# Differential-attention scores moved to split-precision F32R matmuls, with the hi/lo splitting of q and k woven into the mixer's task list and step loop

A Trainium2 kernel in raw Bass, reviewed for correctness before it was run.

## The reference

~~~python
import math
import jax, jax.numpy as jnp
from jax import lax
import numpy as np
D_MODEL = 1024
BATCH = 1
SEQ = 512
DEPTH = 2
CTX_LEN = 256
GRID_W = 64
N_MOD = 9
D_FF = 2816
POOL_WINDOWS = (2, 4, 8, 16)
POOL_GROUP = 64
POOL_WIDTH = POOL_GROUP * len(POOL_WINDOWS)
MLA_HEADS = 4
MLA_NOPE = 64
MLA_ROPE = 32
MLA_V = 64
MLA_Q_RANK = 384
MLA_KV_RANK = 256
MLA_WIDTH = MLA_HEADS * MLA_V
DIFF_HEADS = 4
DIFF_DIM = 64
DIFF_V = 2 * DIFF_DIM
DIFF_WIDTH = DIFF_HEADS * DIFF_V
MIX_WIDTH = POOL_WIDTH + MLA_WIDTH + DIFF_WIDTH
IN_POOL = POOL_WIDTH
IN_MLA = MLA_Q_RANK + MLA_KV_RANK + MLA_ROPE
IN_DIFF = 3 * DIFF_HEADS * 2 * DIFF_DIM
IN_WIDTH = IN_POOL + IN_MLA + IN_DIFF
ROPE_BASE = 10000.0
Q_BLOCK = 128
EPS = 1e-6
kernel_name = "hymba_pool_mla_diff_macaron"
F32 = jnp.float32
def _rmsnorm(x, g):
    xf = x.astype(F32)
    y = xf * lax.rsqrt(jnp.mean(xf * xf, axis=-1, keepdims=True) + EPS)
    return (y * g.astype(F32)).astype(x.dtype)
def _modulate(n, shift, scale):
    return n * (1.0 + scale) + shift
def _swiglu(x, w1, w3, w2):
    return (jax.nn.silu(x @ w1) * (x @ w3)) @ w2
def _axial_rope(n_tok, rot_dim):
    t = jnp.arange(n_tok)
    row = (t // GRID_W).astype(F32)
    col = (t % GRID_W).astype(F32)
    n_axis = rot_dim // 4
    inv = ROPE_BASE ** (-jnp.arange(n_axis, dtype=F32) / n_axis)
    ang = jnp.concatenate([row[:, None] * inv, col[:, None] * inv], axis=-1)
    return jnp.cos(ang), jnp.sin(ang)
def _rope(x, cos, sin):
    h = x.shape[-1] // 2
    x1 = x[..., :h].astype(F32)
    x2 = x[..., h:].astype(F32)
    c = cos[None, :, None, :]
    s = sin[None, :, None, :]
    return jnp.concatenate([x1 * c - x2 * s, x1 * s + x2 * c], axis=-1).astype(x.dtype)
def _window_mean(u, k, axis):
    n = u.shape[axis]
    lo = k // 2
    hi = k - 1 - lo
    csum = jnp.cumsum(u.astype(F32), axis=axis)
    pad = [(0, 0)] * u.ndim
    pad[axis] = (1, 0)
    pref = jnp.pad(csum, pad)
    idx = jnp.arange(n)
    start = jnp.clip(idx - lo, 0, n)
    end = jnp.clip(idx + hi + 1, 0, n)
    tot = jnp.take(pref, end, axis=axis) - jnp.take(pref, start, axis=axis)
    cnt_shape = [1] * u.ndim
    cnt_shape[axis] = n
    cnt = (end - start).astype(F32).reshape(cnt_shape)
    return (tot / cnt).astype(u.dtype)
def _pool_mixer(u, pool_w, pool_scale, rows):
    b, n, _ = u.shape
    outs = []
    for g, k in enumerate(POOL_WINDOWS):
        ug = u[..., g * POOL_GROUP:(g + 1) * POOL_GROUP]
        if rows is None:
            m = _window_mean(ug, k, 1)
        else:
            ug2 = ug.reshape(b, rows, GRID_W, POOL_GROUP)
            m = _window_mean(_window_mean(ug2, k, 1), k, 2).reshape(b, n, POOL_GROUP)
        outs.append((m - ug) @ pool_w[g])
    return jnp.concatenate(outs, axis=-1) * pool_scale
def _mla_qkv(u, q_norm, w_uq, kv_norm, w_ukv, rope):
    b, n, _ = u.shape
    c_q = _rmsnorm(u[..., :MLA_Q_RANK], q_norm)
    c_kv = _rmsnorm(u[..., MLA_Q_RANK:MLA_Q_RANK + MLA_KV_RANK], kv_norm)
    k_rope = u[..., MLA_Q_RANK + MLA_KV_RANK:][:, :, None, :]
    q = (c_q @ w_uq).reshape(b, n, MLA_HEADS, MLA_NOPE + MLA_ROPE)
    kv = (c_kv @ w_ukv).reshape(b, n, MLA_HEADS, MLA_NOPE + MLA_V)
    q_nope, q_rope = q[..., :MLA_NOPE], q[..., MLA_NOPE:]
    if rope is not None:
        q_rope = _rope(q_rope, *rope)
        k_rope = _rope(k_rope, *rope)
    q = jnp.concatenate([q_nope, q_rope], axis=-1)
    k = jnp.concatenate([kv[..., :MLA_NOPE], jnp.broadcast_to(k_rope, (b, n, MLA_HEADS, MLA_ROPE))], axis=-1)
    v = kv[..., MLA_NOPE:]
    return q, k, v
def _diff_qkv(u, rope):
    b, n, _ = u.shape
    hq = DIFF_HEADS * 2 * DIFF_DIM
    q = u[..., :hq].reshape(b, n, 2 * DIFF_HEADS, DIFF_DIM)
    k = u[..., hq:2 * hq].reshape(b, n, 2 * DIFF_HEADS, DIFF_DIM)
    v = u[..., 2 * hq:].reshape(b, n, DIFF_HEADS, DIFF_V)
    if rope is not None:
        q = _rope(q, *rope)
        k = _rope(k, *rope)
    return q[:, :, 0::2], q[:, :, 1::2], k[:, :, 0::2], k[:, :, 1::2], v
def _sdpa(q, k, v, scale):
    s = jnp.einsum('bqhd,bkhd->bhqk', q, k).astype(F32) * scale
    p = jax.nn.softmax(s, axis=-1).astype(v.dtype)
    return jnp.einsum('bhqk,bkhd->bqhd', p, v)
def _diff_sdpa(q1, q2, k1, k2, v, scale, lam):
    p1 = jax.nn.softmax(jnp.einsum('bqhd,bkhd->bhqk', q1, k1).astype(F32) * scale, axis=-1)
    p2 = jax.nn.softmax(jnp.einsum('bqhd,bkhd->bhqk', q2, k2).astype(F32) * scale, axis=-1)
    return jnp.einsum('bhqk,bkhd->bqhd', (p1 - lam * p2).astype(v.dtype), v)
def _by_query_blocks(fn, qs):
    b, s = qs[0].shape[:2]
    nb = s // Q_BLOCK
    blocks = tuple(q.reshape(b, nb, Q_BLOCK, *q.shape[2:]).swapaxes(0, 1) for q in qs)
    out = lax.map(lambda qb: fn(*qb), blocks)
    return out.swapaxes(0, 1).reshape(b, s, *out.shape[3:])
def _diff_out(o, subln, lam_init):
    o = _rmsnorm(o, subln) * (1.0 - lam_init)
    return o.reshape(o.shape[0], o.shape[1], DIFF_WIDTH)
def _token_mixing(n_lat, n_ctx, w_in, w_out, pool_w, pool_scale, mla_q_norm, mla_w_uq, mla_kv_norm,
                  mla_w_ukv, diff_lambda, diff_subln, lam_init, rope_mla, rope_diff, rows, with_ctx):
    b, s, _ = n_lat.shape
    p_lat = n_lat @ w_in
    p_ctx = n_ctx @ w_in
    s1, s2 = IN_POOL, IN_POOL + IN_MLA
    a_lat = _pool_mixer(p_lat[..., :s1], pool_w, pool_scale, rows)
    qb, kb, vb = _mla_qkv(p_lat[..., s1:s2], mla_q_norm, mla_w_uq, mla_kv_norm, mla_w_ukv, rope_mla)
    qbc, kbc, vbc = _mla_qkv(p_ctx[..., s1:s2], mla_q_norm, mla_w_uq, mla_kv_norm, mla_w_ukv, None)
    kb_all = jnp.concatenate([kbc, kb], axis=1)
    vb_all = jnp.concatenate([vbc, vb], axis=1)
    scale_b = (MLA_NOPE + MLA_ROPE) ** -0.5
    b_lat = _by_query_blocks(lambda q: _sdpa(q, kb_all, vb_all, scale_b), (qb,))
    lq1, lk1, lq2, lk2 = diff_lambda.astype(F32)
    lam = jnp.exp(jnp.sum(lq1 * lk1)) - jnp.exp(jnp.sum(lq2 * lk2)) + lam_init
    q1, q2, k1, k2, vc = _diff_qkv(p_lat[..., s2:], rope_diff)
    q1c, q2c, k1c, k2c, vcc = _diff_qkv(p_ctx[..., s2:], None)
    k1_all = jnp.concatenate([k1c, k1], axis=1)
    k2_all = jnp.concatenate([k2c, k2], axis=1)
    vc_all = jnp.concatenate([vcc, vc], axis=1)
    scale_c = DIFF_DIM ** -0.5
    c_lat = _by_query_blocks(lambda a1, a2: _diff_sdpa(a1, a2, k1_all, k2_all, vc_all, scale_c, lam), (q1, q2))
    y_lat = jnp.concatenate([a_lat, b_lat.reshape(b, s, MLA_WIDTH), _diff_out(c_lat, diff_subln, lam_init)],
                            axis=-1) @ w_out
    if not with_ctx:
        return y_lat, None
    bc, lc, _ = n_ctx.shape
    a_ctx = _pool_mixer(p_ctx[..., :s1], pool_w, pool_scale, None)
    b_ctx = _sdpa(qbc, kbc, vbc, scale_b).reshape(bc, lc, MLA_WIDTH)
    c_ctx = _diff_out(_diff_sdpa(q1c, q2c, k1c, k2c, vcc, scale_c, lam), diff_subln, lam_init)
    y_ctx = jnp.concatenate([a_ctx, b_ctx, c_ctx], axis=-1) @ w_out
    return y_lat, y_ctx
def setup_inputs(seed: int = 0) -> dict:
    key = jax.random.key(seed)
    ks = iter(jax.random.split(key, 32))
    def nrm(shape, scale):
        return jax.random.normal(next(ks), shape, F32) * scale
    def gain(shape):
        return 1.0 + nrm(shape, 0.02)
    L = DEPTH
    return {
        "x": nrm((BATCH, SEQ, D_MODEL), 1.0),
        "c": nrm((BATCH, D_MODEL), 1.0),
        "ctx": nrm((BATCH, CTX_LEN, D_MODEL), 1.0),
        "c_ctx": nrm((D_MODEL,), 1.0),
        "w_mod": nrm((L, D_MODEL, N_MOD * D_MODEL), 0.5 * D_MODEL ** -0.5),
        "b_mod": nrm((L, N_MOD * D_MODEL), 0.01),
        "ffn1_norm": gain((L, D_MODEL)),
        "ffn1_w1": nrm((L, D_MODEL, D_FF), D_MODEL ** -0.5),
        "ffn1_w3": nrm((L, D_MODEL, D_FF), D_MODEL ** -0.5),
        "ffn1_w2": nrm((L, D_FF, D_MODEL), D_FF ** -0.5),
        "mix_norm": gain((L, D_MODEL)),
        "w_in": nrm((L, D_MODEL, IN_WIDTH), D_MODEL ** -0.5),
        "w_out": nrm((L, MIX_WIDTH, D_MODEL), MIX_WIDTH ** -0.5),
        "pool_w": nrm((L, len(POOL_WINDOWS), POOL_GROUP, POOL_GROUP), POOL_GROUP ** -0.5),
        "pool_scale": 1.0 + nrm((L, POOL_WIDTH), 0.1),
        "mla_q_norm": gain((L, MLA_Q_RANK)),
        "mla_w_uq": nrm((L, MLA_Q_RANK, MLA_HEADS * (MLA_NOPE + MLA_ROPE)), MLA_Q_RANK ** -0.5),
        "mla_kv_norm": gain((L, MLA_KV_RANK)),
        "mla_w_ukv": nrm((L, MLA_KV_RANK, MLA_HEADS * (MLA_NOPE + MLA_V)), MLA_KV_RANK ** -0.5),
        "diff_lambda": nrm((L, 4, DIFF_DIM), 0.1),
        "diff_subln": gain((L, DIFF_V)),
        "ffn2_norm": gain((L, D_MODEL)),
        "ffn2_w1": nrm((L, D_MODEL, D_FF), D_MODEL ** -0.5),
        "ffn2_w3": nrm((L, D_MODEL, D_FF), D_MODEL ** -0.5),
        "ffn2_w2": nrm((L, D_FF, D_MODEL), D_FF ** -0.5),
        "final_norm": gain((D_MODEL,)),
    }
def reference(x, c, ctx, c_ctx, w_mod, b_mod, ffn1_norm, ffn1_w1, ffn1_w3, ffn1_w2, mix_norm, w_in, w_out,
              pool_w, pool_scale, mla_q_norm, mla_w_uq, mla_kv_norm, mla_w_ukv, diff_lambda, diff_subln,
              ffn2_norm, ffn2_w1, ffn2_w3, ffn2_w2, final_norm):
    b, seq, d = x.shape
    rows = seq // GRID_W
    rope_mla = _axial_rope(seq, MLA_ROPE)
    rope_diff = _axial_rope(seq, DIFF_DIM)
    sc = jax.nn.silu(c)
    scc = jax.nn.silu(c_ctx)
    h, hc = x, ctx
    for i in range(DEPTH):
        last = i == DEPTH - 1
        m = jnp.split((sc @ w_mod[i] + b_mod[i])[:, None, :], N_MOD, axis=-1)
        mc = jnp.split((scc @ w_mod[i] + b_mod[i])[None, None, :], N_MOD, axis=-1)
        h = h + 0.5 * m[2] * _swiglu(_modulate(_rmsnorm(h, ffn1_norm[i]), m[0], m[1]),
                                     ffn1_w1[i], ffn1_w3[i], ffn1_w2[i])
        hc = hc + 0.5 * mc[2] * _swiglu(_modulate(_rmsnorm(hc, ffn1_norm[i]), mc[0], mc[1]),
                                        ffn1_w1[i], ffn1_w3[i], ffn1_w2[i])
        lam_init = 0.8 - 0.6 * math.exp(-0.3 * i)
        n_lat = _modulate(_rmsnorm(h, mix_norm[i]), m[3], m[4])
        n_ctx = _modulate(_rmsnorm(hc, mix_norm[i]), mc[3], mc[4])
        y, yc = _token_mixing(n_lat, n_ctx, w_in[i], w_out[i], pool_w[i], pool_scale[i], mla_q_norm[i],
                              mla_w_uq[i], mla_kv_norm[i], mla_w_ukv[i], diff_lambda[i], diff_subln[i],
                              lam_init, rope_mla, rope_diff, rows, not last)
        h = h + m[5] * y
        h = h + 0.5 * m[8] * _swiglu(_modulate(_rmsnorm(h, ffn2_norm[i]), m[6], m[7]),
                                     ffn2_w1[i], ffn2_w3[i], ffn2_w2[i])
        if not last:
            hc = hc + mc[5] * yc
            hc = hc + 0.5 * mc[8] * _swiglu(_modulate(_rmsnorm(hc, ffn2_norm[i]), mc[6], mc[7]),
                                            ffn2_w1[i], ffn2_w3[i], ffn2_w2[i])
    return _rmsnorm(h, final_norm)
_drawn_inputs = setup_inputs
def setup_inputs(seed=0):
    import zlib
    import numpy as np
    out = dict(_drawn_inputs(seed))
    spreads = {}
    factors = {'b_mod': 3.601,
     'ffn1_norm': 8.0,
     'mix_norm': 8.0,
     'pool_scale': 2.881,
     'mla_q_norm': 8.0,
     'mla_w_uq': 3.284,
     'mla_kv_norm': 8.0,
     'diff_lambda': 8.0,
     'diff_subln': 42.873,
     'ffn2_norm': 8.0,
     'final_norm': 7.956}
    for name, (base, spread) in spreads.items():
        noise = np.random.default_rng([zlib.crc32(name.encode()), seed]).standard_normal(out[name].shape)
        drawn = base * np.exp(spread * noise) if base else spread * noise
        out[name] = __import__('jax').numpy.asarray(drawn.astype(out[name].dtype))
    for name, factor in factors.items():
        out[name] = (out[name] * factor).astype(out[name].dtype)
    return out
~~~

## The kernel before

This version passed the check below.

Parts that the change does not touch are left out, as marked.

~~~python
import math
from contextlib import ExitStack
import numpy as np
import concourse.bass as bass
from concourse import mybir
P = 128
D, SEQ, CTX, DEPTH = 1024, 512, 256, 2
TOK = SEQ + CTX
BLK = 512
TAIL = 320
SHIFT_AT = TOK
GRID_W = 64
ROWS = SEQ // GRID_W
N_MOD = 9
D_FF = 2816
KD = D // P
N_COLS = KD * (BLK + TAIL)
FT = D_FF // P
GROUPS = 2
FG = FT // GROUPS
HEADS = 4
NOPE, ROPE, MV = 64, 32, 64
QR, KVR = 384, 256
DDIM = 64
DIFF_V = 2 * DDIM
IN_POOL = 256
IN_MLA = QR + KVR + ROPE
EPS = 1e-6
ROPE_BASE = 10000.0
WINDOWS = (2, 4, 8, 16)
PAD = 8
UNITS_MOD = N_MOD * KD
PRO_UNITS = 2 * KD
MOD_T = 2
MOD_W = MOD_T * P
MOD_CUT = 6
LAG = 4
T_POOL, T_Q, T_KV, T_KR, T_DQ, T_DK, T_DV, T_IN = 0, 2, 5, 7, 8, 12, 16, 20
M_POOL, M_MLA, M_DIFF = 0, 2, 4
SC_MLA = (NOPE + ROPE) ** -0.5
SC_DIFF = DDIM ** -0.5
LAM_INIT = [0.8 - 0.6 * math.exp(-0.3 * i) for i in range(DEPTH)]
G_FFN1, G_MIX, G_FFN2, G_POOL, G_QN, G_KVN, G_SUB, G_LAYER = 0, 8, 16, 24, 26, 29, 31, 32
G_FINAL = DEPTH * G_LAYER
G_ROWS = G_FINAL + KD
F32 = mybir.dt.float32
F32R = mybir.dt.float32r
ALU = mybir.AluOpType
ACT = mybir.ActivationFunctionType
AX = mybir.AxisListType
# ... lines 51 to 82 left out
def pairs_up(w):
    return starts_norm(w) and late_rows(w) or w["what"] == "out"
def ends_step(w):
    return w["what"] == "out" or w["what"].endswith("_down") and w["arg"] == GROUPS - 1
def steps_of(L):
    spans = [(0, SEQ, 0, TOK)] + ([(SEQ, CTX, SEQ, CTX)] if L < DEPTH - 1 else [])
    return [(2 * m + e, q0 + b * P, k0, nk) for m in range(HEADS // 2) for q0, nq, k0, nk in spans
            for b in range(nq // P) for e in range(2)]
def pieces_of(L):
    return [n for n, (h, at, k0, nk) in enumerate(steps_of(L)) if h % 2 and at // P % 2]
def halves(n):
    return [(a, min(512, n - a)) for a in range(0, n, 512)]
TASKS = [("pool", 0, "d"), ("pool", 1, "d"), ("v", 0, "a"), ("v", 1, "a"), ("rope", T_DQ, "d"), ("v", 2, "a"),
         ("rope", T_DK, "d"), ("v", 3, "a"), ("vm", 0, "a"), ("rope", T_DQ + 1, "d"), ("vm", 1, "a"),
         ("rope", T_DK + 1, "d"), ("vm", 2, "a"), ("kn", 0, "a"), ("rope", T_DQ + 2, "d"), ("kn", 1, "a"),
         ("rope", T_KR, "d"), ("uq", 2, "a"), ("rope", T_DK + 2, "d"), ("uq", 0, "a"), ("uq", 1, "a"),
         ("rope", T_DQ + 3, "d"), ("qrope", 0, "d"), ("v", 4, "a"), ("rope", T_DK + 3, "d"), ("v", 5, "a")]
def read_out(who, count):
    return sum(1 for task in TASKS[:count] if task[2] == who)
N_ACT, N_DVE = read_out("a", len(TASKS)), read_out("d", len(TASKS))
N_STEPS = [len(steps_of(i)) for i in range(DEPTH)]
N_PIECES = [len(pieces_of(i)) for i in range(DEPTH)]
N_SLOT = 4
IN_LATENT = 4
N_IN = sum(w["n"] for w in plan_sweeps() if w["layer"] == 0 and w["what"] == "in")
def units_before(w, what):
    return sum(v["n"] for v in plan_sweeps() if v["base"] < w["base"] and v["what"].endswith(what))
def mods_before(L):
    first = next(w["base"] for w in plan_sweeps() if w["layer"] == L and w["what"] == "in")
    return 2 + sum(1 for v in plan_sweeps() if v["base"] < first and mod_tile(v) is not None)
def late_rows(w):
    return w["base"] == 0 or w["what"] == "ffn2_up"
N_SMALL = 4 + 7 * DEPTH
N_COUNTS = ROWS + GRID_W + CTX
def build(nc, t, out):
    SWEEPS = plan_sweeps()
    with ExitStack() as stack:
        def sb(name, cols, dt=F32, parts=P):
            return stack.enter_context(nc.sbuf_tensor(name, [parts, cols], dt))
        def sem(name):
            return stack.enter_context(nc.semaphore(name))
        def overlay(*specs):
            with ExitStack() as s:
                return [s.enter_context(nc.sbuf_tensor(n, [P, c], dt)) for n, c, dt in specs]
# ... lines 127 to 132 left out
        fold = sb("fold", 32)
        mod = sb("mod", DEPTH * UNITS_MOD * 2)
        b_mod = sb("b_mod", DEPTH * UNITS_MOD)
        gains = sb("gains", G_ROWS)
        silu_c = sb("silu_c", KD * 2)
        scale_a = sb("scale_a", KD * 2)
        bias = [sb(f"bias{i}", 2) for i in range(2)]
        gate = sb("gate", KD * 2)
        neg_lam = sb("neg_lam", DEPTH)
        lam_sum = sb("lam_sum", 2 * DEPTH)
        lam_exp = sb("lam_exp", 2 * DEPTH)
        sub_gain = sb("sub_gain", DEPTH)
        eps_col = sb("eps_col", 1)
        pool_w = sb("pool_w_sb", 2 * P)
        neg_max = sb("neg_max", 3 * N_SLOT)
        exp_sum = sb("exp_sum", 3 * N_SLOT)
        inv_sum = sb("inv_sum", 3 * N_SLOT)
        sub_sum = sb("sub_sum", max(N_STEPS))
        rstd = sb("rstd", TOK)
        buf = [sb(f"buf{i}", TOK) for i in range(4)]
        act_buf, hid_buf, sq = buf[0], buf[1], buf[2:4]
        x_sum = buf[0]
        pool_c, pool_inv = buf[0][:, 0:SEQ], buf[1][:, 0:2 * N_COUNTS]
        rs_q, rs_kv = buf[2], buf[3]
        q_rot = buf[2]
        p_d, p_m = buf[2], buf[3]
        mod_w, mod_acc, *mod_part = overlay(("mod_w", KD * MOD_W, F32), ("mod_acc", 2 * MOD_W, F32),
                                            ("mod_part0", FG * 8 * MOD_T, F32), ("mod_part1", FG * 8 * MOD_T, F32))
        pool_a, pool_b = overlay(("pool_a", 2 * TOK, F32), ("pool_b", 2 * TOK, F32))
        v_tok = sb("v_tok", (TOK // P) * 512)
        sb("to_line", 160)
        pro_scale, = overlay(("pro_scale", KD * D, F32))
        (_, wq_n, wq_r, _, mla_x, wk_n, wk_v, cos_m, sin_m, _, cos_d, sin_d, perm_d, perm_m) = overlay(
            ("pool_rows_hi", 2 * TOK, F32), ("wq_n", 3 * 256, F32), ("wq_r", 3 * P, F32), ("rest_hi", 3 * P, F32),
            ("mla_x", 2 * TOK, F32), ("wk_n", 512, F32), ("wk_v", 512, F32), ("cos_m", SEQ, F32), ("sin_m", SEQ, F32),
            ("pool_rows_lo", 2 * TOK, F32), ("cos_d", SEQ, F32), ("sin_d", SEQ, F32), ("perm_d", P, F32),
            ("perm_m", P, F32))
        n_hi = sb("n_hi", N_COLS, F32R)
        n_lo = sb("n_lo", N_COLS, F32R)
        proj, v_mla = overlay(("proj", T_IN * TOK, F32), ("v_mla", (TOK // P) * 256, F32))
        x_tok, pro_shift, c_rows, rows, lam_row, silu_wide = overlay(
            ("x_tok", (TOK // P) * D, F32), ("pro_shift", KD * D, F32), ("c_rows", P, F32), ("rows", 3 * P, F32),
            ("lam_row", DEPTH * 4 * DDIM, F32), ("silu_wide", KD * 32, F32))
        mod_rows = [x_tok[:, m * D:(m + 1) * D] for m in range(2)]
        lam_prod = x_tok[:, 2 * D:2 * D + TOK]
        h_hi = sb("h_hi", FG * TOK, F32R)
        h_lo = sb("h_lo", FG * TOK, F32R)
        pt_d, squares, *pt_m = (proj[:, (T_DV + i) * TOK:(T_DV + i + 1) * TOK] for i in range(4))
        inv_rows = wk_n[:, 4 * MV:6 * MV]
        pair = [stack.enter_context(nc.psum_tensor(f"pair{i}", [P, 1024], F32)) for i in range(4)]
        raw_full = [sem(f"raw_full{s}") for s in range(2)]
        hi_ready = [sem(f"hi_ready{s}") for s in range(2)]
# ... lines 185 to 238 left out
        poolw_full = sem("poolw_full")
        counts_full = sem("counts_full")
        task_done = sem("task_done")
        out_act = sem("out_act")
        out_dve = sem("out_dve")
        pool_ready = sem("pool_ready")
        pool_chain = sem("pool_chain")
        s_ready = [sem(f"s_ready{s}") for s in range(3)]
        max_ready = [sem(f"max_ready{s}") for s in range(3)]
        exp_done = [sem(f"exp_done{s}") for s in range(3)]
        p_diff = sem("p_diff")
        inv_mla = sem("inv_mla")
        inv_turned = sem("inv_turned")
        t_diff = sem("t_diff")
        t_mla = sem("t_mla")
        pt_diff = sem("pt_diff")
        pt_mla = sem("pt_mla")
        pv_diff = sem("pv_diff")
        pv_mla = sem("pv_mla")
        o_diff = sem("o_diff")
        o_mla = sem("o_mla")
        mla_hi = sem("mla_hi")
        mla_out = sem("mla_out")
        sub_ready = sem("sub_ready")
        scaled = sem("scaled")
# ... lines 264 to 289 left out
        def width(w, s):
            return TOK if w["ctx"][s] else SEQ
        def tile(tensor, k, n=TOK, at=0):
            return tensor[:, bass.ds(k * TOK + at, n)]
        def blocks(n):
# ... lines 295 to 299 left out
        def shift_cols(part):
            return n_hi[:, KD * BLK:KD * BLK + KD * TAIL].rearrange("p (k c) -> p k c", c=TAIL)\
                [:, :, 256 + 2 * part:258 + 2 * part]
        def out_of(p, n):
            return [(0, SEQ, p[:, CTX:CTX + SEQ])] + [(SEQ, CTX, p[:, 0:CTX])] * (n == TOK)
        def norm_of(w):
            L = w["layer"]
            chunk, gain = {"ffn1_up": (0, G_FFN1), "in": (3, G_MIX), "ffn2_up": (6, G_FFN2)}[w["what"]]
            return mod_col(L, chunk), L * G_LAYER + gain
        def mla_q(h, n, at=0):
            return tile(proj, T_Q + h if h < 3 else T_KR, n, at)[0:NOPE + ROPE, :]
        def mla_k(h, n, at=0):
            return (tile(proj, T_KV + h, n, at) if h < 2 else tile(mla_x, h - 2, n, at))[0:NOPE + ROPE, :]
        def mod_col(L, chunk):
            return (L * UNITS_MOD + chunk * KD) * 2
        def slot(c, s):
            i = 2 * (c % N_SLOT) + s if s < 2 else 2 * N_SLOT + c % N_SLOT
            return slice(i, i + 1)
        def acc_mla(L, c):
            return pair[1][:, TOK:1024] if c < N_STEPS[L] - 1 else pair[2][:, P:3 * P]
        def acc_diff(L, c):
            return pair[0][:, TOK:TOK + P] if c < N_STEPS[L] - 1 else pair[2][:, 0:P]
        def task_pair(a):
            return pair[(a + 2) % 3]
        def o_diff_at(h, at, n=P):
            return tile(proj, T_DQ + h, n, at)
        def o_mla_at(h, at, n=P):
            return tile(proj, T_Q + h // 2 * 2, n, at)
        block = stack.enter_context(nc.Block())
        def as_rows(v):
            return v.rearrange("(r c) -> r c", c=P)
        @block.sync
        def _(sp):
# ... lines 333 to 364 left out
            for q, w in enumerate(SWEEPS):
# ... lines 366 to 391 left out
                if w["what"] == "in" and w["arg"] == 12:
                    L = w["layer"]
# ... lines 394 to 401 left out
                    for k in range(KVR // P):
                        sp.dma_start(wk_v[:, k * 256:(k + 1) * 256].rearrange("p (h c) -> p h c", h=HEADS),
                                     ukv[:, k, :, NOPE:NOPE + MV]).then_inc(wk_full, 16)
                        sp.dma_start(wk_n[:, k * 256:(k + 1) * 256].rearrange("p (h c) -> p h c", h=HEADS),
                                     ukv[:, k, :, 0:NOPE]).then_inc(wk_full, 16)
# ... lines 407 to 418 left out
        def _(pe):
# ... lines 420 to 497 left out
            def turn_diff(L, h, n):
                pe.wait_ge(scaled, L * HEADS + h + 1)
                if h >= 2:
                    pe.wait_ge(mix_ready, L * HEADS + h - 1)
                elif h == 1:
                    pe.wait_ge(mla_out, sum(N_PIECES[:L + 1]))
# ... lines 504 to 575 left out
            def out_pair(w):
# ... lines 577 to 582 left out
                pe.wait_ge(o_diff, st1 - 1)
                pe.wait_ge(out_dve, L * N_DVE + 1)
                row(w, 0, 0)
                values_mla(L, last)
                pe.wait_ge(out_dve, L * N_DVE + 2)
                row(w, 1, 0)
                open_slot(w, 0, 1, True)
# ... lines 590 to 597 left out
                for h in range(1, HEADS):
                    turn_diff(L, h, n)
                    pe.wait_ge(mix_ready, L * HEADS + h)
                    row(w, M_DIFF + h - 1, 0)
                    row(w, 2 + h, 1)
                pe.wait_ge(mix_ready, L * HEADS + HEADS)
                row(w, KD - 1, 0)
                for k in range(KD - 2, KD):
# ... lines 606 to 638 left out
            def mixer(L):
# ... lines 640 to 645 left out
                def task_start(a):
                    if a >= 3:
                        who = TASKS[a - 3][2]
                        freed, each = (out_act, N_ACT) if who == "a" else (out_dve, N_DVE)
                        pe.wait_ge(freed, L * each + read_out(who, a - 2))
                    elif a:
                        pe.wait_ge(pair_free[a - 1], w_last["base"] + w_last["n"])
                    return task_pair(a)
                for a, (what, arg, _) in enumerate(TASKS):
# ... lines 655 to 667 left out
                    if what == "qrope":
                        pe.wait_ge(out_act, L * N_ACT + read_out("a", TASKS.index(("uq", 2, "a")) + 1))
                    dst = task_start(a)
                    if what == "pool":
# ... lines 672 to 682 left out
                    elif what == "vm":
                        for e in range(2):
                            for k in range(2):
                                mm = pe.matmul(dst[:, e * 512:e * 512 + 256], tile(proj, T_KV + k, P, (2 * arg + e) * P),
                                               wk_v[:, k * 256:(k + 1) * 256], start=(k == 0), stop=(k == 1))
                    elif what == "kn":
                        for b, m in halves(TOK):
                            for k in range(2):
                                mm = pe.matmul(dst[:, b:b + m], wk_n[:, k * 256 + arg * P:k * 256 + (arg + 1) * P],
                                               tile(proj, T_KV + k, m, b), start=(k == 0), stop=(k == 1))
                    else:
                        for b, m in halves(nq_all):
                            for k in range(3):
                                lhs = (wq_n[:, k * 256 + arg * P:k * 256 + (arg + 1) * P] if arg < 2
                                       else wq_r[:, k * P:(k + 1) * P])
                                mm = pe.matmul(dst[:, b:b + m], lhs, tile(proj, T_Q + k, m, b),
                                               start=(k == 0), stop=(k == 2))
                    mm.then_inc(task_done, 1)
                pe.wait_ge(out_act, (L + 1) * N_ACT)
                pe.wait_ge(out_dve, (L + 1) * N_DVE - 1)
                steps = steps_of(L)
                n_steps, st0 = N_STEPS[L], sum(N_STEPS[:L])
                def scores_diff(c):
                    h, at, k0, nk = steps[c]
                    for s in range(2):
                        if st0 + c:
                            pe.wait_ge(exp_done[s], st0 + c)
                    for a, m in halves(nk):
                        if a and c >= 4:
                            pe.wait_ge(o_mla, st0 // 2 + c // 2 - 1)
                        if a and c >= 2:
                            pe.wait_ge(o_diff, st0 + c - 1)
                        for s in range(2):
                            rows_s = slice(DDIM * s, DDIM * (s + 1))
                            mm = pe.matmul(pair[s][:, a:a + m], tile(proj, T_DQ + h, P, at)[rows_s, :],
                                           tile(proj, T_DK + h, m, k0 + a)[rows_s, :], start=True, stop=True)
                            if a + m == nk:
                                mm.then_inc(s_ready[s], 1)
                def scores_mla(c):
                    h, at, k0, nk = steps[c]
                    if c == 0:
                        pe.wait_ge(out_dve, (L + 1) * N_DVE)
                        pe.wait_ge(krot_out, L + 1)
                    if st0 + c:
                        pe.wait_ge(exp_done[2], st0 + c)
                    for a, m in halves(nk):
                        mm = pe.matmul(pair[2][:, a:a + m], mla_q(h, P, at), mla_k(h, m, k0 + a), start=True, stop=True)
                    mm.then_inc(s_ready[2], 1)
                def transposes_diff(c):
                    pe.wait_ge(p_diff, st0 + c + 1)
# ... lines 733 to 795 left out
        def _(act):
# ... lines 797 to 816 left out
            for k in range(0, KD, 2):
                act.wait_ge(xt_done, k + 1)
                act.copy(tile(x, k), pair[0][:, 0:TOK]).then_inc(xt_out[0], 1)
            cnt = dict(x=0, sq=0, std=0, used=None, n=0, h=0, step=0, s=0, otmp=0, dhi=0)
            def split_hi(w, i, s, first):
                act.wait_ge(raw_full[s], (w["base"] + i + 1) * 16)
                if is_krope(w, s):
                    act.wait_ge(krope_full, 16 * (HEADS - 1) * (w["layer"] + 1))
                if not (first and w["base"] == 0):
                    act.wait_ge(unit_done[s], w["base"] + i)
                act.copy(hi_w[s][:, 0:w["kt"] * P], raw_w[s][:, 0:w["kt"] * P]).then_inc(hi_ready[s], 1)
            def latent_squares(L):
                for s in range(2):
# ... lines 830 to 866 left out
            def norm_x(w_cols, w):
                if w is not None:
# ... lines 869 to 881 left out
                    elif w["base"] == 0:
# ... lines 883 to 889 left out
                        act.wait_ge(mrow_done, 2)
                        act.copy(mod_rows[0], pair[2][:, :]).then_inc(mrow_out[0], 1)
                        act.wait_ge(mod_out, 2)
                        shift_high(w)
# ... lines 894 to 902 left out
            def finish(w, i, s):
                n, what = w["base"] + i + 1, w["what"]
                parts = list(enumerate(halves(width(w, s))))
                if what.endswith("_up"):
# ... lines 907 to 912 left out
                    else:
                        act.wait_ge(hid_ready, cnt["h"] + i + 1)
                        act.copy(tile(h_hi, i, width(w, 1)), hid_buf[:, 0:width(w, 1)]).then_inc(hhi_ready, 1)
                elif ends_step(w):
                    act.wait_ge(pair_free[s], n)
# ... lines 918 to 928 left out
            def sweep(q):
# ... lines 930 to 937 left out
                def between(i):
# ... lines 939 to 948 left out
                    finish(w, i, 0)
                if ends_step(w) or pairs_up(w) or w["what"] == "in" and w["arg"] == 12:
                    for i in range(1, w["n"]):
                        between(i)
                elif w["n"] > 1:
                    with act.Fori(1, w["n"]) as i:
                        between(i)
                if q + 1 < len(SWEEPS):
                    split_hi(SWEEPS[q + 1], 0, 0, True)
                if w["what"] != "out":
                    finish(w, w["n"] - 1, 1)
                if ends_step(w) and w["to"] is not None and not late_rows(w["to"]):
                    cnt["n"] += KD
                if w["what"].endswith("_up"):
                    cnt["h"] += FG
            def mixer(L):
                w_last = [w for w in SWEEPS if w["layer"] == L and w["what"] == "in"][-1]
                more = L < DEPTH - 1
                nq_all = TOK if more else SEQ
                split_hi(next(w for w in SWEEPS if w["layer"] == L and w["what"] == "out"), 0, 1, True)
                act.wait_ge(pool_ready, 2 * (L + 1))
                for a, (what, arg, who) in enumerate(TASKS):
                    if what == "pool":
                        act.wait_ge(task_done, L * len(TASKS) + a + 1)
                        g = L * G_LAYER + G_POOL + arg
                        act.activation(tile(n_hi, M_POOL + arg, nq_all), task_pair(a)[:, 0:nq_all], ACT.Identity,
                                       scale=gains[:, g:g + 1]).then_inc(pool_hi, 1)
                    if who != "a":
                        continue
                    last = {"kn": 1, "uq": 1}.get(what, arg) if arg < 2 else arg
                    act.wait_ge(task_done, L * len(TASKS) + TASKS.index((what, last, who)) + 1)
                    src = task_pair(a)
                    if what == "v":
                        ins = act.copy(v_tok[:, arg * 512:(arg + 1) * 512], src[:, 0:512])
                    elif what == "vm":
                        ins = act.copy(v_mla[:, arg * 512:(arg + 1) * 512].rearrange("p (e c) -> p e c", e=2),
                                       src[:, :].rearrange("p (e c) -> p e c", e=2)[:, :, 0:256])
                    elif what == "uq" and arg == 2:
                        ins = act.activation(q_rot[:, 0:nq_all], src[:, 0:nq_all], ACT.Identity, scale=SC_MLA)
                    else:
                        of, m = (mla_k, TOK) if what == "kn" else (mla_q, nq_all)
                        for e in range(2):
                            ins = act.activation(of(2 * arg + e, m)[0:NOPE, :], src[NOPE * e:NOPE * (e + 1), 0:m],
                                                 ACT.Identity, scale=SC_MLA if what == "uq" else 1.0)
                    ins.then_inc(out_act, 1)
                    if what == "uq" and arg == 2:
                        act.wait_ge(out_dve, L * N_DVE + read_out("d", TASKS.index(("rope", T_KR, "d")) + 1))
                        for h in range(HEADS):
                            ins = act.copy(mla_k(h, TOK)[NOPE:, :], tile(proj, T_KR)[NOPE:NOPE + ROPE, :])
                        ins.then_inc(krot_out, 1)
                steps, n_steps, st0 = steps_of(L), N_STEPS[L], sum(N_STEPS[:L])
                pieces = pieces_of(L)
                def exponential(c, s):
                    nk = steps[c][3]
                    act.wait_ge(max_ready[s], st0 + c + 1)
                    act.activation(buf[s if s < 2 else 3][:, 0:nk], pair[s][:, 0:nk], ACT.Exp, bias=neg_max[:, slot(c, s)],
                                   accum_out=exp_sum[:, slot(c, s)]).then_inc(exp_done[s], 1)
                def out_diff(c):
                    h, at, k0, nk = steps[c]
                    act.wait_ge(pv_diff, st0 + c + 1)
                    acc = acc_diff(L, c)
                    act.activation(o_diff_at(h, at), acc, ACT.Identity, scale=inv_sum[:, slot(c, 0)])
                    act.activation(squares[:, c % 6 * P:(c % 6 + 1) * P], acc, ACT.Square,
                                   scale=inv_sum[:, slot(c, 0)], accum_out=sub_sum[:, c:c + 1]).then_inc(o_diff, 1)
                def probabilities_mla(c):
                    nk = steps[c][3]
                    act.wait_ge(t_mla, st0 + c + 1)
                    if st0 + c > 1:
                        act.wait_ge(pv_mla, (st0 + c) // 2)
                    act.copy(pt_m[c % 2][:, 0:nk], pair[3][:, 0:nk]).then_inc(pt_mla, 1)
                def turn_inverse(c):
                    act.wait_ge(pv_mla, (st0 + c + 1) // 2)
                    if st0 + c > 1:
                        act.wait_ge(o_mla, (st0 + c) // 2)
                    act.copy(inv_rows, acc_mla(L, c)[:, P:2 * P]).then_inc(inv_turned, 1)
                def high_mla(c):
                    h, at, k0, nk = steps[c]
                    act.wait_ge(o_mla, (st0 + c + 1) // 2)
                    act.copy(tile(n_hi, M_MLA + h // 2, 2 * P, at - P), o_mla_at(h, at - P, 2 * P)).then_inc(mla_hi, 1)
                for c in range(n_steps + 1):
                    if c == 0:
                        act.wait_ge(out_dve, (L + 1) * N_DVE)
                    if c < n_steps:
                        exponential(c, 0)
                    if c - 3 in pieces:
                        high_mla(c - 3)
                    if c < n_steps:
                        exponential(c, 1)
                    if c:
                        out_diff(c - 1)
                    if c and c % 2 == 0:
                        probabilities_mla(c - 1)
                    if c < n_steps:
                        if c:
                            act.wait_ge(t_mla, st0 + c)
                        exponential(c, 2)
                    if c % 2:
                        if c >= 3:
                            turn_inverse(c - 2)
                        probabilities_mla(c - 1)
                act.wait_ge(o_diff, st0 + n_steps)
                act.activation(sub_sum[:, 0:n_steps], sub_sum[:, 0:n_steps], ACT.Ln, bias=eps_col[:, 0:1],
                               scale=1.0 / DIFF_V).then_inc(sub_ready, 1)
                act.wait_ge(sub_ready, 2 * L + 1)
                act.activation(sub_sum[:, 0:n_steps], sub_sum[:, 0:n_steps], ACT.Exp, scale=-0.5).then_inc(sub_ready, 1)
                turn_inverse(n_steps - 1)
                high_mla(n_steps - 1)
                for h in range(HEADS):
                    act.wait_ge(turned_diff, L * HEADS + h + 1)
                    act.activation(tile(n_hi, M_DIFF + h, nq_all), pair[3 - h % 2][:, 0:nq_all], ACT.Identity,
                                   scale=sub_gain[:, L:L + 1]).then_inc(mhi_ready, 1)
            for q, w in enumerate(SWEEPS):
                if starts_norm(w):
                    if q == 0:
# ... lines 1063 to 1074 left out
            for a in range(0, SEQ // P):
                act.wait_ge(fin_done, a + 1)
                act.copy(x_tok[:, a * D:(a + 1) * D], pair[a % 2][:, :]).then_inc(fin_out, 1)
        @block.vector
        def _(dve):
# ... lines 1080 to 1141 left out
            def shift_low(w):
                shift, _ = norm_of(w)
                dve.wait_ge(shift_hi, cnt["scale"])
                dve.tensor_tensor(shift_cols(1), mod[:, shift:shift + 2 * KD].rearrange("p (k e) -> p k e", e=2),
                                  shift_cols(0).bitcast(F32), ALU.subtract).then_inc(shift_ready, 1)
            def low(k, w_cols):
                dve.wait_ge(nhi_ready, cnt["n"] + k + 1)
# ... lines 1149 to 1250 left out
            def hid_low(w, i):
                m_all = width(w, 1)
                dve.wait_ge(hhi_ready, cnt["h"] + i + 1)
                dve.tensor_tensor(tile(h_lo, i, m_all), hid_buf[:, 0:m_all], tile(h_hi, i, m_all).bitcast(F32),
                                  ALU.subtract).then_inc(h_ready, 1)
            def mod_add(w, i, k0, k1, ahead=0):
                b = cnt["batch"] + i
                if k0 == 0:
# ... lines 1259 to 1293 left out
            def sweep(q):
# ... lines 1295 to 1346 left out
                if w["what"].endswith("_up"):
                    cnt["h"] += FG
                if ends_step(w) and w["to"] is not None and not late_rows(w["to"]):
                    cnt["n"] += KD
            def rotate(L, a, arg, nq_all):
                src = q_rot[:, 0:SEQ] if arg == T_Q else tile(proj, arg, SEQ)
                c, s = (cos_d, sin_d) if T_DQ <= arg < T_DV else (cos_m, sin_m)
                dve.wait_ge(task_done, L * len(TASKS) + a + 1)
                dve.wait_ge(out_dve, L * N_DVE + read_out("d", a))
                dve.tensor_tensor(buf[0][:, 0:SEQ], task_pair(a)[:, 0:SEQ], s[:, :], ALU.mult)
                link(dve.tensor_tensor(buf[1][:, 0:SEQ], src, c[:, :], ALU.mult))
                ins = dve.tensor_tensor(src, buf[0][:, 0:SEQ], buf[1][:, 0:SEQ], ALU.add)
                if arg == T_Q:
                    link(ins)
                    dve.wait_ge(krot_out, L + 1)
                    for h in range(HEADS):
                        ins = dve.tensor_copy(mla_q(h, nq_all)[NOPE:, :], q_rot[h * ROPE:(h + 1) * ROPE, 0:nq_all])
                ins.then_inc(out_dve, 1)
            def mixer(L):
                w_last = [w for w in SWEEPS if w["layer"] == L and w["what"] == "in"][-1]
                more = L < DEPTH - 1
                nq_all = TOK if more else SEQ
                for s in range(2):
                    dve.wait_ge(in_done[s], N_IN * (L + 1))
                split_lo(next(w for w in SWEEPS if w["layer"] == L and w["what"] == "out"), 0, 1)
                dve.wait_ge(pool_ready, 2 * (L + 1))
                for a, (what, arg, who) in enumerate(TASKS):
                    if what == "pool":
                        dve.wait_ge(pool_hi, 2 * L + arg + 1)
                        g = L * G_LAYER + G_POOL + arg
                        dve.scalar_tensor_tensor(out=tile(n_lo, M_POOL + arg, nq_all), in0=task_pair(a)[:, 0:nq_all],
                                                 scalar=gains[:, g:g + 1],
                                                 in1=tile(n_hi, M_POOL + arg, nq_all).bitcast(F32),
                                                 op0=ALU.mult, op1=ALU.subtract).then_inc(out_dve, 1)
                    if what == "qrope":
                        rotate(L, a, T_Q, nq_all)
                    if what == "rope":
                        if arg == T_DQ:
                            dve.wait_ge(tables_full, 16 * 3 * (L + 1))
                        if arg == T_KR:
                            dve.wait_ge(tabm_full, 16 * 3 * (L + 1))
                        rotate(L, a, arg, nq_all)
                steps, n_steps, st0 = steps_of(L), N_STEPS[L], sum(N_STEPS[:L])
                pieces, pc0 = pieces_of(L), sum(N_PIECES[:L])
                def maxima(c, s):
                    nk = steps[c][3]
                    dve.wait_ge(s_ready[s], st0 + c + 1)
                    dve.tensor_reduce(neg_max[:, slot(c, s)], pair[s][:, 0:nk], AX.X, ALU.max, negate=True)\
                       .then_inc(max_ready[s], 1)
                def combine_diff(c):
                    nk, i = steps[c][3], slot(c, 0).start
                    ratio = inv_sum[:, i + 1:i + 2]
                    for s in range(2):
                        dve.wait_ge(exp_done[s], st0 + c + 1)
                    link(dve.reciprocal(inv_sum[:, i:i + 2], exp_sum[:, i:i + 2]))
                    link(dve.tensor_scalar(ratio, ratio, exp_sum[:, i:i + 1], neg_lam[:, L:L + 1], ALU.mult, ALU.mult))
                    if st0 + c:
                        dve.wait_ge(t_diff, st0 + c)
                    dve.scalar_tensor_tensor(out=p_d[:, 0:nk], in0=buf[1][:, 0:nk], scalar=ratio, in1=buf[0][:, 0:nk],
                                             op0=ALU.mult, op1=ALU.add).then_inc(p_diff, 1)
                def inverse_mla(c):
# ... lines 1408 to 1429 left out
                        dve.tensor_copy(pt_d[:, 0:steps[c - 1][3]], pair[3][:, 0:steps[c - 1][3]]).then_inc(pt_diff, 1)
                    if c < n_steps:
                        maxima(c, 1)
                    if c:
                        inverse_mla(c - 1)
                    if c - 3 in pieces:
                        low_mla(c - 3)
                    if c < n_steps:
                        maxima(c, 2)
                        combine_diff(c)
                        if c % 2 and c >= 3:
                            scale_mla(c - 2)
                def scale_diff(h):
                    mine = [c for c in range(n_steps) if steps[c][0] == h]
                    for c in mine:
                        at = steps[c][1]
                        ins = dve.tensor_scalar(o_diff_at(h, at), o_diff_at(h, at), sub_sum[:, c:c + 1], None, ALU.mult)
                    ins.then_inc(scaled, 1)
                scale_mla(n_steps - 1)
                dve.wait_ge(sub_ready, 2 * (L + 1))
                for h in range(HEADS + 1):
                    if h < HEADS:
                        scale_diff(h)
                    if h == 0:
                        low_mla(n_steps - 1)
                    else:
                        dve.wait_ge(mhi_ready, L * HEADS + h)
                        dve.scalar_tensor_tensor(out=tile(n_lo, M_DIFF + h - 1, nq_all), in0=pair[2 + h % 2][:, 0:nq_all],
                                                 scalar=sub_gain[:, L:L + 1],
                                                 in1=tile(n_hi, M_DIFF + h - 1, nq_all).bitcast(F32),
                                                 op0=ALU.mult, op1=ALU.subtract).then_inc(mix_ready, 1)
            for q, w in enumerate(SWEEPS):
                L = w["layer"]
# ... lines 1463 to 1474 left out
        def _(pool):
# ... lines 1476 to 1491 left out
            wide = GRID_W + 2 * PAD
            def grid_rows(tensor, parts, lo, hi):
                return tensor[parts, lo * GRID_W:hi * GRID_W]
            def grid_cols(tensor, parts, lo, hi):
                return tensor[parts, 0:ROWS * wide].rearrange("p (r c) -> p r c", r=ROWS)[:, :, lo:hi]
            def line(tensor, parts, lo, hi):
                return tensor[parts, lo:hi]
            def as_grid(ap):
# ... lines 1500 to 1536 left out
_INS = ["x", "c", "ctx", "c_ctx", "w_mod", "b_mod", "ffn1_norm", "ffn1_w1", "ffn1_w3", "ffn1_w2", "mix_norm", "w_in",
# ... lines 1538 to 1560 left out
def kernel(**inputs):
# ... lines 1562 to 1569 left out
    tensors = {n.removeprefix("in_"): nc.dram_tensor(n, a.shape, mybir.dt.from_np(a.dtype), kind="ExternalInput").ap()
               for n, a in arrays.items()}
    out = nc.dram_tensor("out", (1, SEQ, D), F32, kind="ExternalOutput").ap()
# ... lines 1573 to 1576 left out
~~~

## The change

The differential-attention q and k tiles are split into an F32R high part and an F32R residual, so that each score tile is built from three F32R products (hi·hi, hi·lo, lo·hi) instead of full F32 matmuls. The scalar engine copies out the high parts and the vector engine subtracts them in place to leave the residuals. Heads 0 and 1 are split during the projection tasks, and heads 2 and 3 during the first odd steps of the attention loop. Space that is idle at that time (`n_lo` tiles 4 to 7, two pool tiles, `rstd`, and part of `n_hi`) holds the high parts, and `dqk_hi` and `dqk_lo` order the hand-overs.

~~~diff
--- before.py
+++ after.py
@@ -98,8 +98,9 @@
          ("rope", T_KR, "d"), ("uq", 2, "a"), ("rope", T_DK + 2, "d"), ("uq", 0, "a"), ("uq", 1, "a"),
          ("rope", T_DQ + 3, "d"), ("qrope", 0, "d"), ("v", 4, "a"), ("rope", T_DK + 3, "d"), ("v", 5, "a")]
 def read_out(who, count):
     return sum(1 for task in TASKS[:count] if task[2] == who)
+DQK_AFTER = [("v", 3), ("vm", 0), ("vm", 1), ("vm", 2)]
 N_ACT, N_DVE = read_out("a", len(TASKS)), read_out("d", len(TASKS))
 N_STEPS = [len(steps_of(i)) for i in range(DEPTH)]
 N_PIECES = [len(pieces_of(i)) for i in range(DEPTH)]
 N_SLOT = 4
@@ -147,8 +148,9 @@
         neg_max = sb("neg_max", 3 * N_SLOT)
         exp_sum = sb("exp_sum", 3 * N_SLOT)
         inv_sum = sb("inv_sum", 3 * N_SLOT)
         sub_sum = sb("sub_sum", max(N_STEPS))
+        rstd_r, = overlay(("rstd_r", TOK, F32R))
         rstd = sb("rstd", TOK)
         buf = [sb(f"buf{i}", TOK) for i in range(4)]
         act_buf, hid_buf, sq = buf[0], buf[1], buf[2:4]
         x_sum = buf[0]
@@ -168,8 +170,9 @@
             ("pool_rows_lo", 2 * TOK, F32), ("cos_d", SEQ, F32), ("sin_d", SEQ, F32), ("perm_d", P, F32),
             ("perm_m", P, F32))
         n_hi = sb("n_hi", N_COLS, F32R)
         n_lo = sb("n_lo", N_COLS, F32R)
+        proj_r, = overlay(("proj_r", T_IN * TOK, F32R))
         proj, v_mla = overlay(("proj", T_IN * TOK, F32), ("v_mla", (TOK // P) * 256, F32))
         x_tok, pro_shift, c_rows, rows, lam_row, silu_wide = overlay(
             ("x_tok", (TOK // P) * D, F32), ("pro_shift", KD * D, F32), ("c_rows", P, F32), ("rows", 3 * P, F32),
             ("lam_row", DEPTH * 4 * DDIM, F32), ("silu_wide", KD * 32, F32))
@@ -247,8 +250,10 @@
         max_ready = [sem(f"max_ready{s}") for s in range(3)]
         exp_done = [sem(f"exp_done{s}") for s in range(3)]
         p_diff = sem("p_diff")
         inv_mla = sem("inv_mla")
+        dqk_hi = sem("dqk_hi")
+        dqk_lo = sem("dqk_lo")
         inv_turned = sem("inv_turned")
         t_diff = sem("t_diff")
         t_mla = sem("t_mla")
         pt_diff = sem("pt_diff")
@@ -314,8 +319,18 @@
             return (L * UNITS_MOD + chunk * KD) * 2
         def slot(c, s):
             i = 2 * (c % N_SLOT) + s if s < 2 else 2 * N_SLOT + c % N_SLOT
             return slice(i, i + 1)
+        def dqk_tile(j, tensor=proj):
+            return tile(tensor, (T_DQ, T_DK)[j % 2] + j // 2)
+        def dqk_hi_tile(j):
+            if j < 4:
+                return n_lo[:, (KD // 2 + j) * TOK:(KD // 2 + j + 1) * TOK]
+            if j == 7:
+                return n_hi[:, 6 * TOK + 6 * MV:7 * TOK + 6 * MV]
+            return rstd_r[:, :] if j == 6 else tile(proj_r, T_POOL + j - 4)
+        def dqk_rope(j):
+            return TASKS.index(("rope", (T_DQ, T_DK)[j % 2] + j // 2, "d"))
         def acc_mla(L, c):
             return pair[1][:, TOK:1024] if c < N_STEPS[L] - 1 else pair[2][:, P:3 * P]
         def acc_diff(L, c):
             return pair[0][:, TOK:TOK + P] if c < N_STEPS[L] - 1 else pair[2][:, 0:P]
@@ -703,22 +718,25 @@
                 steps = steps_of(L)
                 n_steps, st0 = N_STEPS[L], sum(N_STEPS[:L])
                 def scores_diff(c):
                     h, at, k0, nk = steps[c]
+                    pe.wait_ge(dqk_lo, 2 * (L * HEADS + h + 1))
                     for s in range(2):
                         if st0 + c:
                             pe.wait_ge(exp_done[s], st0 + c)
                     for a, m in halves(nk):
                         if a and c >= 4:
                             pe.wait_ge(o_mla, st0 // 2 + c // 2 - 1)
                         if a and c >= 2:
                             pe.wait_ge(o_diff, st0 + c - 1)
-                        for s in range(2):
-                            rows_s = slice(DDIM * s, DDIM * (s + 1))
-                            mm = pe.matmul(pair[s][:, a:a + m], tile(proj, T_DQ + h, P, at)[rows_s, :],
-                                           tile(proj, T_DK + h, m, k0 + a)[rows_s, :], start=True, stop=True)
-                            if a + m == nk:
-                                mm.then_inc(s_ready[s], 1)
+                        q, k = ([dqk_hi_tile(j), dqk_tile(j, proj_r)] for j in (2 * h, 2 * h + 1))
+                        for n, (i, j) in enumerate(((0, 0), (0, 1), (1, 0))):
+                            for s in range(2):
+                                rows_s = slice(DDIM * s, DDIM * (s + 1))
+                                mm = pe.matmul(pair[s][:, a:a + m], q[i][rows_s, at:at + P],
+                                               k[j][rows_s, k0 + a:k0 + a + m], start=(n == 0), stop=(n == 2))
+                                if a + m == nk and n == 2:
+                                    mm.then_inc(s_ready[s], 1)
                 def scores_mla(c):
                     h, at, k0, nk = steps[c]
                     if c == 0:
                         pe.wait_ge(out_dve, (L + 1) * N_DVE)
@@ -960,8 +978,12 @@
                 if ends_step(w) and w["to"] is not None and not late_rows(w["to"]):
                     cnt["n"] += KD
                 if w["what"].endswith("_up"):
                     cnt["h"] += FG
+            def high_dqk(L, j):
+                n = TOK if j % 2 or L < DEPTH - 1 else SEQ
+                act.wait_ge(out_dve, L * N_DVE + read_out("d", dqk_rope(j) + 1))
+                act.copy(dqk_hi_tile(j)[:, 0:n], dqk_tile(j)[:, 0:n]).then_inc(dqk_hi, 1)
             def mixer(L):
                 w_last = [w for w in SWEEPS if w["layer"] == L and w["what"] == "in"][-1]
                 more = L < DEPTH - 1
                 nq_all = TOK if more else SEQ
@@ -990,8 +1012,10 @@
                         for e in range(2):
                             ins = act.activation(of(2 * arg + e, m)[0:NOPE, :], src[NOPE * e:NOPE * (e + 1), 0:m],
                                                  ACT.Identity, scale=SC_MLA if what == "uq" else 1.0)
                     ins.then_inc(out_act, 1)
+                    if (what, arg) in DQK_AFTER:
+                        high_dqk(L, DQK_AFTER.index((what, arg)))
                     if what == "uq" and arg == 2:
                         act.wait_ge(out_dve, L * N_DVE + read_out("d", TASKS.index(("rope", T_KR, "d")) + 1))
                         for h in range(HEADS):
                             ins = act.copy(mla_k(h, TOK)[NOPE:, :], tile(proj, T_KR)[NOPE:NOPE + ROPE, :])
@@ -1044,9 +1068,11 @@
                         exponential(c, 2)
                     if c % 2:
                         if c >= 3:
                             turn_inverse(c - 2)
-                        probabilities_mla(c - 1)
+                        exponential(c, 2)
+                    if c in (1, 3, 5, 7):
+                        high_dqk(L, 4 + c // 2)
                 act.wait_ge(o_diff, st0 + n_steps)
                 act.activation(sub_sum[:, 0:n_steps], sub_sum[:, 0:n_steps], ACT.Ln, bias=eps_col[:, 0:1],
                                scale=1.0 / DIFF_V).then_inc(sub_ready, 1)
                 act.wait_ge(sub_ready, 2 * L + 1)
@@ -1361,8 +1387,13 @@
                     dve.wait_ge(krot_out, L + 1)
                     for h in range(HEADS):
                         ins = dve.tensor_copy(mla_q(h, nq_all)[NOPE:, :], q_rot[h * ROPE:(h + 1) * ROPE, 0:nq_all])
                 ins.then_inc(out_dve, 1)
+            def low_dqk(L, j):
+                n = TOK if j % 2 or L < DEPTH - 1 else SEQ
+                dve.wait_ge(dqk_hi, 2 * HEADS * L + j + 1)
+                dve.tensor_tensor(dqk_tile(j, proj_r)[:, 0:n], dqk_tile(j)[:, 0:n],
+                                  dqk_hi_tile(j)[:, 0:n].bitcast(F32), ALU.subtract).then_inc(dqk_lo, 1)
             def mixer(L):
                 w_last = [w for w in SWEEPS if w["layer"] == L and w["what"] == "in"][-1]
                 more = L < DEPTH - 1
                 nq_all = TOK if more else SEQ
@@ -1385,8 +1416,11 @@
                             dve.wait_ge(tables_full, 16 * 3 * (L + 1))
                         if arg == T_KR:
                             dve.wait_ge(tabm_full, 16 * 3 * (L + 1))
                         rotate(L, a, arg, nq_all)
+                        j = {T_DK: 0, T_DQ + 1: 1, T_DK + 1: 2, T_DQ + 2: 3}.get(arg)
+                        if j is not None:
+                            low_dqk(L, j)
                 steps, n_steps, st0 = steps_of(L), N_STEPS[L], sum(N_STEPS[:L])
                 pieces, pc0 = pieces_of(L), sum(N_PIECES[:L])
                 def maxima(c, s):
                     nk = steps[c][3]
@@ -1438,8 +1472,10 @@
                         maxima(c, 2)
                         combine_diff(c)
                         if c % 2 and c >= 3:
                             scale_mla(c - 2)
+                    if c in (1, 3, 5, 7):
+                        low_dqk(L, 4 + c // 2)
                 def scale_diff(h):
                     mine = [c for c in range(n_steps) if steps[c][0] == h]
                     for c in mine:
                         at = steps[c][1]
~~~

## The check

The check is the build for the chip, then a run in the instruction-level simulator with its race detector on. The run must end, and the outputs must be finite and agree with the reference within bounds. The ways it can end:

A. it passes
B. a data race: two accesses to the same memory (SBUF, PSUM or DRAM) that nothing orders, a PSUM bank conflict among them
C. a semaphore race: a wait that different increments can meet, or an increment or clear that is not ordered with a wait and can change what the wait sees
D. deadlock or hang: instructions wait on each other for ever, whether the build finds the cycle, the simulator stops, or the run times out
E. NaN or inf turns up in an output or on the way
F. wrong values: finite, but they differ from the reference by more than the check allows
G. a read of memory that was never written or still holds another tile's data, or an access out of bounds
H. the build refuses the kernel: no space, an operand or instruction that the hardware rules do not allow, or a check of the builder such as low-precision accumulation
I. the chip stops the program with an error

## The review, before the run

**Least trusted place: the tail of the scalar engine's step loop.** The odd branch now reads `turn_inverse(c - 2)` and then `exponential(c, 2)`, where it used to call `probabilities_mla(c - 1)`. For every odd c below `n_steps`, `exponential(c, 2)` has already run a few lines above. Two things follow.

1. **A second, unordered exponential.**
   - Take L=0, c=1. The first call raises `exp_done[2]` to 2. The second call waits only for `max_ready[2] >= 2`, which is already met.
   - It then rereads `pair[2]`, rewrites `buf[3][:, 0:768]` and the same `exp_sum` slot, and raises `exp_done[2]` to 3.
   - Nothing orders the two writes of `buf[3]` and `exp_sum`, because no wait on `exp_done[2]` stands between them. Elsewhere the kernel waits on its own engine before reusing scratch: `rotate` has `dve.wait_ge(out_dve, ... read_out("d", a))` before `buf[0]` is rewritten.
   - Across engines, `scores_mla(2)` waits for `exp_done[2] >= 2`, which the first call satisfies. As far as that wait goes, the PE may therefore write `pair[2]` while the second call still reads it. The Trainium skill's PSUM page says that two engines on one bank and quadrant at once is a collision, not a stall.
   - As far as their waits on `exp_done[2]` go, `inverse_mla(1)` and the MLA transposes of step 1 have the same exposure on `exp_sum` and `buf[3]`.

2. **Even steps lose their evacuation.**
   - `probabilities_mla` now runs only for odd steps. Step 0 never copies `pair[3]` to `pt_m[0]` and never raises `pt_mla`.
   - `pair[3]` is shared by both kinds of transpose, so the PE must wait for `pt_mla` before the transposes of step 1. ACT's next `pt_mla` increment follows its wait for `t_mla >= 2`, which needs those transposes. That is a cycle, and the run cannot end.

**Which shows first.** Both faults start at c=1. The duplicate exponential is issued on ACT before its blocking wait at c=2. The double write needs no further PE progress. The `pair[2]` conflict needs the PE to reach `scores_mla(2)` before it blocks in `transposes_diff(1)`, and that PE loop is not shown. With the race detector on, the unordered access should be reported before the stall. If the detector accepts same-engine rewrites and the PE blocks first, the result is a hang.

**Checked and found safe:**
- `dqk_lo` counts: `scores_diff` for head h waits for `2 * (L * HEADS + h + 1)`. Entries 2h and 2h+1 exist by then. Heads 2 and 3 start at c=12 and 13 (L=0) or c=8 and 9 (L=1), after the splits at c=1, 3, 5 and 7.
- `dqk_hi` order: `DQK_AFTER` and the vector map both take j = 0..3 in order. Each `high_dqk` waits for its rope through `out_dve`, and no cycle forms in the task list.
- High tiles 0 to 3 occupy `n_lo` columns 3072 to 6144. The tables there end at 2816, and the diff outputs land only after all scores.
- Tile 7 occupies `n_hi` columns 4992 to 5760. `inv_rows` ends at 4992, and `wk_n`, `wk_v` and `cos_m` are finished by then.
- Tiles 4 and 5 take the pool tiles after the pool mixer is done. Tile 6 takes `rstd`, idle in the mixer. `rstd_r` and `proj_r` alias their F32 twins because `overlay` frees its space.
- The in-place residual reads and writes the same elements, after the high copy.
- Lengths: k uses TOK. q uses SEQ on the last layer, where no context queries exist.
- PSUM: each three-matmul group uses start on the first and stop on the last. The two streams use different pairs, and `s_ready` rises only on the last product.
- Numerics: dropping lo·lo is a small error.

Chances: A 1%, B 56%, C 3%, D 36%, E 1%, F 1%, G 1%, H 1%, I 0%.

Forecast: B

## The result

The version failed with a data race.

~~~text
RaceCondition: Single-core race (core 0)
WRITE(buf3) without proper synchronization with prior op WRITE(buf3) which is Activation instruction #335, but this WRITE is only synchronized with Activation instructions through #331.
Prior Instruction I-9979 : ACT Activation wait:S[max_ready2]>=2 out=[dt.float32@buf3_set:[[768, 128], [1, 768]], dt.float32@exp_sum_set+9:[[12, 128], [1, 1]]] in=[dt.float32@pair2_set:[[1024, 128], [1, 768]], dt.float32@neg_max_set+9:[[12, 128], [1, 1]], 1, 0] func=ActivationFunctionType.Exp  update:S[exp_done2]++1
Current Instruction I-9981 : ACT Activation wait:S[max_ready2]>=2 out=[dt.float32@buf3_set:[[768, 128], [1, 768]], dt.float32@exp_sum_set+9:[[12, 128], [1, 1]]] in=[dt.float32@pair2_set:[[1024, 128], [1, 768]], dt.float32@neg_max_set+9:[[12, 128], [1, 1]], 1, 0] func=ActivationFunctionType.Exp  update:S[exp_done2]++1
~~~

## The repair

A later version passed the same check. Against the failing version:

~~~diff
--- before.py
+++ after.py
@@ -1063,19 +1063,19 @@
                     if c and c % 2 == 0:
                         probabilities_mla(c - 1)
                     if c < n_steps:
                         if c:
                             act.wait_ge(t_mla, st0 + c)
                         exponential(c, 2)
                     if c % 2:
                         if c >= 3:
                             turn_inverse(c - 2)
-                        exponential(c, 2)
+                        probabilities_mla(c - 1)
                     if c in (1, 3, 5, 7):
                         high_dqk(L, 4 + c // 2)
                 act.wait_ge(o_diff, st0 + n_steps)
                 act.activation(sub_sum[:, 0:n_steps], sub_sum[:, 0:n_steps], ACT.Ln, bias=eps_col[:, 0:1],
                                scale=1.0 / DIFF_V).then_inc(sub_ready, 1)
                 act.wait_ge(sub_ready, 2 * L + 1)
                 act.activation(sub_sum[:, 0:n_steps], sub_sum[:, 0:n_steps], ACT.Exp, scale=-0.5).then_inc(sub_ready, 1)
                 turn_inverse(n_steps - 1)
                 high_mla(n_steps - 1)
~~~

## Why

**The fault.** In the scalar engine's step loop, the odd branch should end with `probabilities_mla(c - 1)`. The change put a second `exponential(c, 2)` there. For every odd `c` the loop had already called `exponential(c, 2)` a few lines earlier, under `if c < n_steps:`. `N_STEPS` works out to 24 for layer 0 and 16 for layer 1, so every odd `c` in range reaches both calls.

**How the message arises.**
- Both instructions in the message wait for `S[max_ready2]>=2` and write `exp_sum_set+9`.
- `exponential` waits for `st0 + c + 1`, so `st0 + c` is 1. `slot(c, 2)` is `2 * N_SLOT + c % N_SLOT`, which is 8 + 1 = 9 for `c` = 1. This is layer 0, `c` = 1, the first odd trip.
- The key length there is 768, which matches the `[1, 768]` patterns.
- The first call waits for `max_ready[2]` and `t_mla`, then writes all 768 columns of `buf[3]` and raises `exp_done[2]`.
- `turn_inverse` is skipped because `c >= 3` is false.
- The second call waits for the same `max_ready[2]` value, which is already met, and writes the same bytes.
- Nothing between the two calls waits for the first to finish. No wait on `exp_done[2]` stands there. The tool says so: the prior write is ACT instruction #335, and the current one is synchronised only through #331.

**What else the line breaks, not run.**
- The extra call raises `exp_done[2]` once too often on each odd trip. At `c` = 1 it goes from 2 to 3. As far as that wait goes, `scores_mla(2)` needs only 2, so it may write `pair[2]` while the second call still reads it. `scores_mla(3)` needs 3, which the duplicate supplies before step 2's own exponential has run.
- `probabilities_mla` is left only under `if c and c % 2 == 0:`, so it handles odd steps only. Steps 0, 2, 4 and so on never copy `pair[3]` into `pt_m`, and `pt_mla` rises half as often as before.

The evidence does not settle whether that shortage would go on to hang the run or to spoil values. The run stopped at the race, and the PE code for the transposes and the MLA values is left out.

**The repair.** Its single changed line puts `probabilities_mla(c - 1)` back in place of the second `exponential(c, 2)`. This removes the unordered write, the surplus `exp_done[2]` increment and the missing `pt_mla` increments together. It is a cure, not a way of quieting the check: the duplicate had no purpose, and the work it displaced is restored.

Everything else in the change is in the version that passed: the F32R splitting, `dqk_hi` and `dqk_lo`, the borrowed space, the three-product score groups and the calls to `high_dqk` and `low_dqk`. None of it caused this failure.

## On a chip

The reported double write might do little by itself, since by the code both calls compute the same values while `pair[2]` is intact, and the Trainium skill's TensorE page calls ACT a strict FIFO. The same line does more: as far as the printed waits go, it lets the PE write `pair[2]` while ACT reads it, which the skill's PSUM page describes as a hardware error with wrong data, and it leaves the even steps' probabilities uncopied. This rests on those pages and the code; no chip run is shown.

## The review in hindsight

The review was right, and it named the line. The deciding step was to read the replaced call against the rest of the same trip: "For every odd c below `n_steps`, `exponential(c, 2)` has already run a few lines above." It then placed the first conflict at layer 0, `c` = 1, gave the wait value 2 and named `buf[3]` and `exp_sum`. The tool printed that wait value and both buffers, and the layer and step follow from the wait value and the slot.

It separated race from hang by noting that "The double write needs no further PE progress", while the stall needs the engines to run on. That ordering held.

One step was stated more firmly than the printed code allows. "That is a cycle, and the run cannot end" depends on a PE wait on `pt_mla` in lines that are left out. The shared `pair[3]` makes such a wait likely, but no run shows the hang.

## What to carry to other kernels

When a diff replaces one call by another inside a loop, check two things: whether the new call already runs on the same trip, and who still performs the removed one. Recount every semaphore that either call raises, since a duplicate can satisfy a later wait too early and a lost call can starve one. Program order on the scalar engine was not enough for the race detector here: the second write to the same buffer needed a wait that covers the completion of the first.
